# A change to a kernel

A Trainium2 kernel in raw Bass. Each change is traced through the code before it is run; then its result is given, and at the end why.

## The inputs

From the reference program:

~~~python
D_MODEL = 2048
BATCH = 1
SEQ = 256
DEPTH = 2
D_MIX = D_MODEL
EPS = 1e-6
SWA_HEAD_DIM = 64
SWA_HEADS = D_MIX // 2 // SWA_HEAD_DIM
SWA_KV_HEADS = 4
SWA_GROUP = SWA_HEADS // SWA_KV_HEADS
SWA_WIDTH = SWA_HEADS * SWA_HEAD_DIM
SWA_KV_WIDTH = SWA_KV_HEADS * SWA_HEAD_DIM
WINDOW = 128
ROT_DIM = SWA_HEAD_DIM // 4
ROPE_THETA = 500000.0
SG_WIDTH = D_MIX // 4
SG_GROUPS = 8
SG_GROUP_DIM = SG_WIDTH // SG_GROUPS
SG_CHUNK = 128
GLA_HEADS = 4
GLA_WIDTH = D_MIX // 4
GLA_DV = GLA_WIDTH // GLA_HEADS
GLA_DK = GLA_DV // 2
GLA_KEY_WIDTH = GLA_HEADS * GLA_DK
GLA_GATE_RANK = 16
GLA_GATE_TAU = 16.0
GLA_CHUNK = 64
IN_SIZES = (SWA_WIDTH, SWA_KV_WIDTH, SWA_KV_WIDTH,
            SG_WIDTH, SG_WIDTH,
            GLA_KEY_WIDTH, GLA_KEY_WIDTH, GLA_WIDTH,
            GLA_GATE_RANK,
            D_MIX)
IN_PROJ_WIDTH = SWA_WIDTH + 2 * SWA_KV_WIDTH + 2 * SG_WIDTH + 2 * GLA_KEY_WIDTH + GLA_WIDTH + GLA_GATE_RANK + D_MIX
CHUNK = 64
Q_BLOCK = 128
HA = 8
HB = 4
def setup_inputs(seed=0):
    out = dict(first_inputs(seed))
    for name, value in second_inputs(seed + 1).items():
        if name != "x":
            out[name + "_2"] = value
    return out
def setup_inputs(seed=0):
    import zlib
    import numpy as np
    out = dict(_drawn_inputs(seed))
    spreads = {}
    factors = {'swa_sinks': 7.861,
     'sg_ln_g': 6.328,
     'sg_ln_b': 8.0,
     'gla_b_gate': 3.141,
     'gla_norm_g': 2.973,
     'attn_norm_2': 3.655,
     'q_a_norm_2': 8.0,
     'kv_a_norm_2': 8.0,
     'lambda_q1_2': 7.929,
     'lambda_q2_2': 3.064,
     'lambda_k2_2': 3.648,
     'diff_subln_2': 5.616,
     'rel_bias_2': 7.268,
     'final_norm_2': 2.797}
    for name, (base, spread) in spreads.items():
        noise = np.random.default_rng([zlib.crc32(name.encode()), seed]).standard_normal(out[name].shape)
        drawn = base * np.exp(spread * noise) if base else spread * noise
        out[name] = __import__('jax').numpy.asarray(drawn.astype(out[name].dtype))
    for name, factor in factors.items():
        out[name] = (out[name] * factor).astype(out[name].dtype)
    return out
~~~

## The kernel

This version passes the check below. Parts that the changes do not touch are left out, as marked.

~~~python
from contextlib import ExitStack
import math
import numpy as np
import concourse.bass as bass
from concourse import mybir
F32 = mybir.dt.float32
F32R = mybir.dt.float32r
I32 = mybir.dt.int32
ACT = mybir.ActivationFunctionType
ALU = mybir.AluOpType
AX = mybir.AxisListType
P = 128
TOK = 2
D = 2048
KC = D // P
# ... lines 16 to 22 left out
COLS = 512
LINE = 512
HD = 64
QH, KVH = 16, 4
C_Q, C_K, C_V, C_SU, C_SV, C_CQ, C_CK, C_CV, C_CG, C_Z = 0, 1024, 1280, 1536, 2048, 2560, 2816, 3072, 3584, 3600
W1 = 5648
SGG, SGD = 8, 64
# ... lines 30 to 34 left out
HA, NOPE, ROPE, VA = 8, 128, 64, 128
# ... lines 36 to 38 left out
CONST_COLS = {}
# ... lines 40 to 85 left out
class Tally:
    def __init__(self):
        self.n = {}
    def __call__(self, sem, by=1):
        self.n[sem.name] = self.n.get(sem.name, 0) + by
        return self.n[sem.name]
    def so_far(self, sem):
        return self.n.get(sem.name, 0)
class Job:
    def __init__(self, name, w, chunks, ncols, width, lhs, col0=0, lhs0=0, evac="act", swept=False,
                 pinned=False):
        self.name, self.w, self.chunks, self.width, self.lhs = name, w, chunks, width, lhs
        self.kind = name.rstrip("01")
        self.layer = int(name[len(self.kind)])
        self.tiles = ncols // width
        self.col0, self.lhs0, self.evac, self.swept, self.pinned = col0, lhs0, evac, swept, pinned
        self.turns = self.tiles - pinned
        per = max(1, GROUP // width) if width >= 256 else chunks
        self.groups = [(k, min(per, chunks - k)) for k in range(0, chunks, per)]
    def steps(self):
        tiles, groups = range(self.tiles), range(len(self.groups))
        return [(i, j) for j in groups for i in tiles] if self.swept else [(i, j) for i in tiles for j in groups]
def build(nc, io):
    ctx = ExitStack()
    with ctx:
# ... lines 111 to 129 left out
        K = {n: cst[:, a:a + w] for n, (a, w) in CONST_COLS.items()}
# ... lines 131 to 163 left out
        sgwT = at("sgwT", [P, SGG, P], F32, A1.end)
# ... lines 165 to 177 left out
        sgln = A1("sgln", [P, 2, COLS])
# ... lines 179 to 188 left out
        oc = gle[:, :, :, :].rearrange("p a b n -> p (a b n)")
# ... lines 190 to 195 left out
        kv = A2("kv", [P, TOK, HA * (NOPE + VA)])
        probs2 = A2("probs2", [P, 2, COLS])
# ... lines 198 to 221 left out
        junk_m = A2m("junk_m", [P, COLS])
        A3 = Area(hT_at)
        frow = A3("frow", [P, D])
        fx = A3("fx", [P, TOK, D])
        assert A3.end <= hT_at + 2 * 4 * KC * 2 * P
# ... lines 227 to 230 left out
        def sem(name):
            return ctx.enter_context(nc.semaphore(name))
        raw_landed = [sem(f"raw_landed{i}") for i in range(RAW_SLOTS)]
        class S:
            x_landed = sem("x_landed")
            const_landed = sem("const_landed")
            pinned_copied = sem("pinned_copied")
            positions_landed = sem("positions_landed")
            small_landed = sem("small_landed")
            rows_landed = sem("rows_landed")
            out_stored = sem("out_stored")
            hi_ready = sem("hi_ready")
            group_read = sem("group_read")
            group_multiplied = sem("group_multiplied")
            act_evacuated = sem("act_evacuated")
            dve_evacuated = sem("dve_evacuated")
            act_bank_filled = sem("act_bank_filled")
            act_bank_drained = sem("act_bank_drained")
# ... lines 249 to 282 left out
            out_scaled = sem("out_scaled")
# ... lines 284 to 289 stand in the diff
            rope_padded = sem("rope_padded")
# ... lines 291 to 299 left out
        def mod_group(l, block, part):
            src = io["w_modT"][l, block * P:(block + 1) * P, part * GROUP:(part + 1) * GROUP]
# ... lines 302 to 304 left out
        def pace(total, steps):
            return [(s + 1) * total // steps - s * total // steps for s in range(steps)]
        def plan(*parts, mods=()):
# ... lines 308 to 318 left out
            for step, (_, _, times) in enumerate(steps):
# ... lines 320 to 323 left out
                while loaded <= min(step + AHEAD, len(steps) - 1):
                    job, q, _ = steps[loaded]
                    i, j = job.steps()[q]
                    k0, cnt = job.groups[j]
                    c0 = job.col0 + i * job.width
# ... lines 329 to 334 left out
        QUARTERS = 4
        QC = KC // QUARTERS
        hT = (hT_hi, hT_lo)
        def quarter_mods(l, q):
            return [(l, part * KC + q * QC + k, h) for k in range(QC) for part in range(2) for h in range(2)]
        def gate_mods(l):
            return [(l, 2 * KC + k, h) for k in range(KC) for h in range(2)]
        mods_first = [mod_group(*m) for m in quarter_mods(0, 0)]
        mods = [m for q in range(1, QUARTERS) for m in quarter_mods(0, q)] + gate_mods(0)
# ... lines 344 to 351 stand in the diff
                  (Job("rest1", w, KC, rest, rest // 6, hT, col0=3 * COLS), pace(16, 48)),
                  (Job("z1", w, KC, D, COLS, hT, col0=C_Z), pace(16, 32)),
                  (Job("out1", io["w_out"][1], KC, D, COLS, hT, evac="dve"), ())]
        for l in range(DEPTH):
            w = io["w_in_2"][l]
            tile = W2 // 8
            parts += [(job, ()) for job in (
                Job(f"c2{l}", w, KC, 2 * tile, tile, hT),
                Job(f"in2{l}", w, KC, tile, tile, hT, col0=2 * tile),
                Job(f"uq{l}", io["w_uq_2"][l], 3, HA * (NOPE + ROPE), COLS, (cT_hi, cT_lo)),
                Job(f"ukv{l}", io["w_ukv_2"][l], 1, HA * (NOPE + VA), COLS, (cT_hi, cT_lo), lhs0=3),
                Job(f"rest2{l}", w, KC, 5 * tile, tile, hT, col0=3 * tile),
                *[Job(f"{name}{l}", io["w_o_2"][l, k0 * P:(k0 + cnt) * P], cnt, D, COLS, hT, lhs0=k0, evac="dve")
                  for name, k0, cnt in (("oa", 0, 8), ("ob", 8, 4), ("oc", 12, 4))],
                *[job for h in range(2) for job in (
                    Job(f"up{l}{h}", io["w_up_2"][l], KC, UPC, COLS, hT, col0=h * UPC),
                    Job(f"down{l}{h}", io["w_down_2"][l, h * UPC:(h + 1) * UPC], UPC // P, D, COLS, (uT_hi, uT_lo), evac="dve"))])]
        plan(*parts, mods=mods)
# ... lines 370 to 397 left out
        def ahead(jobs_):
            groups = list(each_group(jobs_))
            upto = 0
            for q, group in enumerate(groups):
                end = min(q + AHEAD + 1, len(groups))
                yield (*group, [(job, j, L) for job, i, j, L in groups[upto:end]])
                upto = end
# ... lines 405 to 407 left out
        def finish(steps):
            for _ in steps:
                pass
        def shares(weights):
            return [sum(weights[:k + 1]) / sum(weights) for k in range(len(weights))]
        class Walk:
            def __init__(self, *steps):
                self.steps, self.at = steps, 0
            def upto(self, L):
                while self.at < L:
                    for s_ in self.steps:
                        next(s_)
                    self.at += 1
# ... lines 421 to 426 left out
        def pinned(job, i):
# ... lines 428 to 435 left out
        class Mixer:
# ... lines 437 to 444 left out
            def slots(self):
                return (len(self.prep) + 1) // 2 + len(self.groups) + self.lag
        def repeat(ap, times):
            return ap.unsqueeze(1).broadcast_to([ap.shape[0], times, ap.shape[-1]])
# ... lines 449 to 464 left out
        swa = Mixer(QH, HD, HD ** -0.5, (probs[:, 0], probs[:, 1], probs_more), probsT, padded=lambda l: (S.swa_padded, 2 * (l + 1)))
        swa.q = lambda h: q1T[:, h // 2]
        swa.k = lambda h: k1T[:, h // (QH // KVH)]
        swa.scores = lambda t, hs: paired(swa, t, hs)
        swa.v = lambda h, kk: proj[:, kk, C_V + (h // 4) * HD:C_V + (h // 4 + 1) * HD]
        swa.prep = head_pairs(proj, C_Q, P, P, QH // 2, q1T)
        swa.prep += [(halves(k1T, h), [keys2[t][:, (h + a) * P:(h + a + 1) * P] for a in range(2) for t in range(TOK)])
                     for h in range(0, KVH, 2)]
        swa.masks = lambda t, hs: [(0, len(hs), repeat(K["swa"][:, (1 - t) * P:], len(hs)))]
        swa.out = lambda t, hs: proj[:, t, C_Q + hs[0] * HD:C_Q + (hs[-1] + 1) * HD].rearrange("p (h d) -> p h d", d=HD)
# ... lines 475 to 504 left out
        dif.masks = lambda t, hs: [(j, j + 2, repeat(bias_d[:, hs[j] // 2, (1 - t) * P:], 2)) for j in range(0, len(hs), 2)]
        dif.out = lambda t, u: proj2[:, t, C_QB + (u // 2) * P:C_QB + (u // 2 + 1) * P]
        chk = Mixer(4, P, P ** -0.5, (probs2[:, 0], probs2[:, 1]), probs2T)
# ... lines 508 to 517 left out
        def early(v, lev, all_of_it=False):
            if lev > LEVELS:
# ... lines 520 to 531 stand in the diff
        ROWS1 = 3
        ROWS2 = 4
        def rows_value(block, l, part=None):
            if block == 1:
                return 16 * ROWS1 * (l + 1)
            return 16 * (ROWS1 * DEPTH + ROWS2 * l + (2 if part == "first" else ROWS2))
        def mix1(l):
            return jobs["z0" if l == 0 else "rest1"].L + 2, jobs[f"z{l}"].L + 31, mix1_slots(l)
        def mix_mla(l):
            return jobs[f"rest2{l}"].L + 2, jobs[f"rest2{l}"].L + 28, [1] * (1 + mla.slots())
        def mix_dif(l):
            return jobs[f"rest2{l}"].L + 28, jobs[f"oa{l}"].L + 8, [1] * (dif.slots() + 2)
        def mix_chk(l):
            return jobs[f"oa{l}"].L + 8, jobs[f"ob{l}"].L + 5, [1] * (1 + chk.slots())
        def rstd_value(l, k):
            return 4 * DEPTH + 4 * l + k + 1
        def x_complete(eng, l, half):
            if half == 1:
                eng.wait_ge(S.dve_evacuated, jobs[f"oc{l}"].E + 4)
            elif l:
                eng.wait_ge(S.dve_evacuated, jobs[f"down{l - 1}1"].E + 4)
# ... lines 553 to 555 left out
        def _(sp):
            sp.dma_start(c_row[:].rearrange("p c n -> p (c n)"), io["c"][0].partition_broadcast(P)).then_inc(S.const_landed, 16)
            sp.dma_start(cst[:, 0:CONST_FIRST], io["const"][:, 0:CONST_FIRST]).then_inc(S.const_landed, 16)
            sp.dma_start(cols1[:], io["cols1"]).then_inc(S.const_landed, 16)
            sp.dma_start(x[:], io["x"][0].rearrange("(t p) n -> p t n", p=P)).then_inc(S.x_landed, 16)
# ... lines 561 to 570 left out
            for k, (t, half) in enumerate(((0, 0), (0, 1), (1, 1))):
                c = slice(half * GROUP, (half + 1) * GROUP)
                sp.wait_ge(S.final_ready, k + 1)
                sp.dma_start(io["out"][0, t * P:(t + 1) * P, c], fx[:, t, c]).then_inc(S.out_stored, 16)
            sp.wait_ge(S.out_stored, 64)
        @block.gpsimd
        def _(pool):
            n = Tally()
            def rsqrt(cnt, at=0):
                pool.wait_ge(S.var_ready, n(S.var_ready))
                pool.tensor_tensor(stat[:, 8 + at:8 + at + cnt], stat[:, at:at + cnt], minus_half[:, 0:cnt], ALU.pow
                                   ).then_inc(S.rstd_ready, 1)
            pool.memset(minus_half[:], -0.5).then_inc(S.pool_step, 1)
            pool.wait_ge(S.pool_step, 1)
            pool.dma_start(stat[:, 32:34].bitcast(I32), io["positions"]).then_inc(S.positions_landed, 16)
# ... lines 586 to 589 left out
            rsqrt(2)
            pool.wait_ge(S.group_multiplied, jobs["ind0"].L)
            for dst, src in ((cst[:, CONST_FIRST:], io["const"][:, CONST_FIRST:]), (cols2[:], io["cols2"]),
                             (sinks[:], io["swa_sinks"].partition_broadcast(P)),
                             (gnorm[:], io["gla_norm_g"].partition_broadcast(P)),
                             (gup[:], io["gla_w_gate_up"].rearrange("l r n -> r l n")),
                             (levels[:], io["levels"])):
                pool.dma_start(dst, src).then_inc(S.small_landed, 16)
            for l in range(DEPTH):
                if l:
                    pool.wait_ge(S.x_ready, 4 * l)
                    pool.memset(k1T[HD:P, :, 0], 0.0).then_inc(S.swa_padded, 1)
                    pool.wait_ge(S.swa_padded, 2 * l + 1)
                    pool.memset(k1T[0:HD, :, 1], 0.0).then_inc(S.swa_padded, 1)
                    pool.wait_ge(S.swa_padded, 2 * l + 2)
                pool.dma_start(sgln[:, 0], io["sg_ln_g"][l].partition_broadcast(P)).then_inc(S.rows_landed, 16)
# ... lines 606 to 614 stand in the diff
                x_complete(pool, l, 0)
                pool.memset(krT[ROPE:P, 0], 0.0).then_inc(S.rope_padded, 1)
# ... lines 617 to 619 left out
                pool.dma_start(lam4[:], io["lambdas"][l].partition_broadcast(P)).then_inc(S.rows_landed, 16)
                pool.dma_start(bias_d[:], io["diff_bias"].rearrange("p (h k) -> p h k", h=4)).then_inc(S.rows_landed, 16)
                rsqrt(2)
                rsqrt(4, 4)
# ... lines 624 to 628 left out
                pool.dma_start(bias_c[:], io["rel"][l]).then_inc(S.rows_landed, 16)
                pool.dma_start(subln[:], io["diff_subln_2"][l].partition_broadcast(P)).then_inc(S.rows_landed, 16)
                rsqrt(8)
                rsqrt(2)
            pool.wait_ge(S.group_multiplied, jobs["down11"].L)
            pool.dma_start(frow[:], io["final_norm_2"].partition_broadcast(P)).then_inc(S.rows_landed, 16)
            rsqrt(2)
        @block.scalar
        def _(act):
# ... lines 638 to 704 left out
            def split_bank(dst, b, scale=None, bias=None, layer=None):
                act.wait_ge(S.act_bank_filled, n(S.act_bank_filled))
                if layer is not None:
                    act.wait_ge(S.hcol_ready, QUARTERS * layer + 2 * b // QC + 1)
# ... lines 709 to 712 left out
                if scale is None:
                    act.activation(hf[:, u % 2].rearrange("p c n -> p (c n)"), src, ACT.Copy).then_inc(S.act_bank_drained, 1)
                    act.wait_ge(S.act_bank_drained, n.so_far(S.act_bank_filled))
                else:
                    for c in range(2):
# ... lines 718 to 721 left out
                        a.then_inc(S.act_bank_drained if c else S.act_step, 1)
                    act.wait_ge(S.act_step, n(S.act_step))
                    act.wait_ge(S.act_bank_drained, n.so_far(S.act_bank_filled))
# ... lines 725 to 731 left out
            def squares_of(job, i, junk):
                act.wait_ge(S.dve_evacuated, job.E + i + 1)
                square_sums(i, x, junk)
# ... lines 735 to 744 left out
            def split(job, b):
# ... lines 746 to 748 left out
                elif job.kind == "c2":
                    split_bank(hT_hi, b, cols2[:, l, 0:KC])
                elif job.kind == "uq":
                    split_bank(cT_hi, b, cols2[:, l, 32:36])
                elif job.kind == "up":
                    split_bank(hT_hi, b, cols2[:, l, KC:2 * KC])
                else:
                    split_bank(hT_hi, b)
            def wide():
                prev = None
                for job, i, j, L, splits in ahead(order):
# ... lines 760 to 766 left out
                        split(*turn)
# ... lines 768 to 780 stand in the diff
                            out_squares(job, i)
# ... lines 782 to 784 left out
            def parts_copy(parts, width=COLS, scale=1.0):
                act.wait_ge(S.act_bank_filled, n(S.act_bank_filled))
                b = 6 + (n.so_far(S.act_bank_filled) - 1) % 2
                for p0, p1, dst in parts:
# ... lines 789 to 792 left out
                a.then_inc(S.act_bank_drained, 1)
            def attention(m):
                for i, (parts, sources) in enumerate(m.prep):
                    parts_copy(parts, len(sources) * P)
                    if i % 2 or i == len(m.prep) - 1:
                        yield
                for s in range(len(m.groups) + m.lag):
                    g = s - m.lag + 1
                    if 0 <= g < len(m.groups):
                        bank_copy(m.probsT[:, g % 2])
                    if s < len(m.groups):
                        t, hs = m.groups[s]
                        nk, r = (t + 1) * P, s % 4
                        act.wait_ge(S.neg_max_ready, n(S.neg_max_ready))
                        for j in range(len(hs)):
                            e = m.e(s)[:, j]
                            a = act.activation(e, e, ACT.Exp, bias=smax[:, r, j:j + 1], accum_out=ssum[:, r, j:j + 1])
                            if j < len(hs) - 1:
                                link(a)
                        a.then_inc(S.probs_ready, 1)
                    yield
            f = lambda ap: ap.rearrange("p k n -> p (k n)")
            def gla(l):
# ... lines 816 to 821 left out
                act.activation(f(gle[:, 0]), f(gle[:, 0]), ACT.Ln, bias=K["ones"][:, 0:1]).then_inc(S.gla_ln, 1)
# ... lines 823 to 830 left out
                for _ in range(3):
                    yield
            def mixers1(l):
                if l == 0:
                    d = jobs["ind0"]
                    act.wait_ge(S.group_multiplied, d.L + d.tiles * len(d.groups))
                    for t in range(TOK):
                        a = act.activation(proj[:, t, d.turns * d.width:C_Z], ps[:, bank(d, d.turns, t), 0:d.width], ACT.Copy)
                    a.then_inc(S.pinned_copied, 1)
                    act.wait_ge(S.dve_evacuated, d.E + 6)
                    u = proj[:, :, C_SU:C_CQ]
# ... lines 842 to 848 stand in the diff
                act.wait_ge(S.lam_in, l + 1)
                act.activation(stat[:, 48:50], stat[:, 48:50], ACT.Exp).then_inc(S.lam_exp, 1)
                yield
                yield from attention(mla)
            def dif_steps():
                yield from attention(dif)
                yield
                yield
            def chk_steps():
                yield
                yield from attention(chk)
# ... lines 860 to 865 left out
            walk = Walk(wide())
            for l in range(DEPTH):
# ... lines 868 to 885 left out
                first, last, slots = mix1(l)
                walk.spread(first, last, mixers1(l), slots)
            walk.upto(jobs["c20"].L)
            act.wait_ge(S.small_landed, 16 * 6)
            for l in range(DEPTH):
                c2, oc_, up = (jobs[name] for name in (f"c2{l}", f"oc{l}", f"up{l}0"))
# ... lines 892 to 898 stand in the diff
                    squares_of(jobs[f"down{l - 1}1"], 3, probs2[:, 0])
                walk.upto(c2.L + 18)
                act.wait_ge(S.act_step, n.so_far(S.act_step))
                act.wait_ge(S.act_evacuated, c2.E + 2)
                for j, (t, c0, c1) in enumerate(((0, C_CQ2, C_CKV), (1, C_CQ2, C_CKV), (0, C_CKV, C_KR), (1, C_CKV, C_KR))):
                    act.activation(kv[:, 0, 0:c1 - c0], proj2[:, t, c0:c1], ACT.Square, accum_out=stat[:, 4 + j:5 + j]
                                   ).then_inc(S.squares_ready, 1)
                    act.wait_ge(S.squares_ready, n(S.squares_ready))
                first, last, slots = mix_mla(l)
                walk.spread(first, last, mla_steps(l), slots)
                first, last, slots = mix_dif(l)
# ... lines 910 to 917 stand in the diff
            act.wait_ge(S.columns_ready, 1)
            act.activation(fx[:, 1, 0:GROUP], fx[:, 1, 0:GROUP], ACT.Copy, scale=stat[:, 9:10]).then_inc(S.late_ready, 1)
            act.wait_ge(S.late_ready, 1)
            act.dma_start(io["out"][0, P:2 * P, 0:GROUP], fx[:, 1, 0:GROUP]).then_inc(S.out_stored, 16)
        @block.vector
        def _(dve):
# ... lines 924 to 1001 left out
            def wide():
                prev = None
                for job, i, j, L, splits in ahead(order):
# ... lines 1005 to 1016 left out
                    last = len(job.groups) - 1
                    if prev and (j == min(2 if job.kind == "out" else 1, last) or job.swept):
                        evacuate(*prev)
                        prev = None
# ... lines 1021 to 1024 left out
                    if j == last:
                        prev = (job, i) if job.evac == "dve" and not pinned(job, i) else None
                        if job.kind == "out" and i == job.tiles - 1 or job.name == "down11" and i == job.tiles - 1:
                            evacuate(*prev)
                            prev = None
# ... lines 1030 to 1032 left out
            def final_columns(i, t):
                dve.wait_ge(S.rows_landed, 16 * (ROWS1 * DEPTH + ROWS2 * DEPTH + 1))
# ... lines 1035 to 1059 left out
            def x_variance(parts=D // COLS):
                dve.wait_ge(S.squares_ready, n(S.squares_ready, TOK * parts))
                sum_tiles(parts)
            def sum_tiles(parts=D // COLS):
                link(dve.tensor_reduce(stat[:, 0:2], stat[:, 16:24].rearrange("p (t n) -> p t n", t=TOK)[:, :, 0:parts],
                                       AX.X, ALU.add))
                variance([(0, 2, D)])
            def rstd():
                dve.wait_ge(S.rstd_ready, n.so_far(S.var_ready))
            def rotate(heads_at, cos, sin, half, tmp, out_at=None):
# ... lines 1070 to 1073 left out
                dve.tensor_tensor(c, t2, cos, ALU.mult)
                link(dve.tensor_tensor(d, t1, sin, ALU.mult))
# ... lines 1076 to 1084 stand in the diff
                    if s_ >= m.lag:
                        out(m, s_ - m.lag)
                    yield
            def softmax(m, l, g):
# ... lines 1089 to 1093 left out
                if m is swa:
# ... lines 1095 to 1121 left out
            def rotation1(l):
# ... lines 1123 to 1128 left out
                for t in range(TOK):
                    qk = proj[:, t, 0:heads * HD].rearrange("p (h d) -> p h d", d=HD)
                    cos, sin = repeat(cs1[:, 0, t], heads), repeat(cs1[:, 1, t], heads)
                    link(rotate(lambda a, b: qk[:, :, a:b], cos, sin, HALF, tmp))
                for t in range(TOK):
                    k = proj[:, t, C_K:C_V].rearrange("p (h d) -> p h d", d=HD).unsqueeze(2).broadcast_to([P, KVH, 2, HD])
# ... lines 1135 to 1141 stand in the diff
                else:
                    dve.wait_ge(S.gelu_ready, 1)
                for t in range(TOK):
                    link(dve.bn_stats(bn[:, t], v[:, t]))
                    link(dve.bn_aggr(stat[:, 24 + 2 * t:26 + 2 * t], bn[:, t]))
                    a = dve.tensor_scalar(stat[:, t:t + 1], stat[:, 25 + 2 * t:26 + 2 * t], EPS, None, ALU.add)
                    if t == 0:
                        link(a)
                a.then_inc(S.var_ready, 1)
# ... lines 1151 to 1158 stand in the diff
                    link(dve.tensor_tensor(v[:, t], v[:, t], sgln[:, 0], ALU.mult))
# ... lines 1160 to 1165 stand in the diff
                    for j in range(4):
                        g = 4 * half + j
                        u = proj[:, :, C_SU + g * SGD:C_SU + (g + 1) * SGD]
                        a = dve.scalar_tensor_tensor(out=u, in0=ps[:, b, j * P:(j + 1) * P].rearrange("p (n c) -> p n c", n=TOK),
                                                     scalar=cols1[:, l, 64 + g:65 + g], in1=u, op0=ALU.add, op1=ALU.mult)
                        if j < 3:
                            link(a)
                    drained(a)
                yield
# ... lines 1175 to 1216 left out
            def gla(l):
# ... lines 1218 to 1247 left out
                for t in range(TOK):
                    b = dve_bank()
                    drained(dve.tensor_copy(oc[:, t * COLS:(t + 1) * COLS], ps[:, b]))
                link(dve.tensor_tensor(osq, oc, oc, ALU.mult))
# ... lines 1252 to 1255 left out
                for t in range(TOK):
                    y = proj[:, t, C_CV:C_CV + COLS].rearrange("p (h d) -> p h d", h=GH)
                    link(dve.tensor_tensor(y, oc[:, t * COLS:(t + 1) * COLS].rearrange("p (h d) -> p h d", h=GH),
                                           spread(stat[:, 8 + 4 * t:12 + 4 * t], GDV), ALU.mult))
                    link(dve.tensor_tensor(y, y, repeat(gnorm[:, l], GH), ALU.mult))
                yield
            def mixers1(l):
                if l:
                    yield from rotation1(l)
# ... lines 1265 to 1271 stand in the diff
                dve.wait_ge(S.rows_landed, rows_value(2, l, "first"))
                link(dve.tensor_tensor(lamt[:], lam4[:, 0:2], lam4[:, 2:4], ALU.mult))
# ... lines 1274 to 1276 left out
                for t in range(TOK):
                    q = qm[:, t].rearrange("p (h d) -> p h d", h=HA)
                    cos, sin = K["cos2"][:, 32 * t:32 * t + 32], K["sin2"][:, 32 * t:32 * t + 32]
                    link(rotate(lambda a, b: q[:, :, NOPE + a:NOPE + b], repeat(cos, HA), repeat(sin, HA), 32,
# ... lines 1281 to 1284 left out
                    a = dve.tensor_copy(k_rope[:, t], repeat(kr, 2))
# ... lines 1286 to 1290 left out
            def dif_steps(l, lam_init):
# ... lines 1292 to 1300 left out
                dve.wait_ge(S.rows_landed, rows_value(2, l))
# ... lines 1302 to 1306 left out
            def chk_steps(l):
                dve.wait_ge(S.rows_landed, rows_value(2, l))
# ... lines 1309 to 1346 left out
            walk = Walk(wide())
            for l in range(DEPTH):
# ... lines 1349 to 1354 left out
                first, last, slots = mix1(l)
# ... lines 1356 to 1363 left out
                dve.wait_ge(S.group_read, mod_at[l, 3 * KC - 1, 1] + 1)
# ... lines 1365 to 1375 left out
                dve.wait_ge(S.out_squared, TOK * D // COLS * (l + 1))
# ... lines 1377 to 1385 left out
                else:
                    for i in range(D // COLS):
                        if i == 2:
                            walk.upto(jobs["c20"].L + 1)
# ... lines 1390 to 1392 left out
                dve.wait_ge(S.x_ready, 4 * (l + 1))
# ... lines 1394 to 1400 stand in the diff
                variance([(4, 6, C_CKV), (6, 8, C_KR - C_CKV)])
                first, last, slots = mix_mla(l)
                walk.spread(first, last, mla_steps(l), slots)
# ... lines 1404 to 1407 left out
                first, last, slots = mix_dif(l)
# ... lines 1409 to 1415 stand in the diff
                a = final_columns(3, t)
# ... lines 1417 to 1424 left out
        def _(pe):
            n = Tally()
            def act_bank():
                u = n(S.act_bank_filled) - 1
                if u >= 2:
                    pe.wait_ge(S.act_bank_drained, u - 1)
                return 6 + u % 2
            def dve_bank():
                u = n(S.dve_bank_filled) - 1
# ... lines 1434 to 1441 stand in the diff
                b = act_bank()
                for j, s in enumerate(sources):
                    mm = pe.transpose(ps[0:rows, b, j * P:(j + 1) * P], s, ident)
                mm.then_inc(S.act_bank_filled, 1)
            def multiply(job, i, j, L):
                hi, lo = job.lhs
                T = job.T + i
                if j == 0 and job.swept and i == 2:
                    dve_done()
                elif j == 0 and T >= 2 and not pinned(job, i):
                    before = next(b for b in order if b.T <= T - 2 < b.T + b.turns)
                    if before.kind == "out":
                        pe.wait_ge(S.out_squared, TOK * (before.layer * before.tiles + T - 2 - before.T + 1))
                    pe.wait_ge(S.act_evacuated if before.evac == "act" else S.dve_evacuated,
# ... lines 1456 to 1458 left out
                for c in range(cnt):
# ... lines 1460 to 1462 left out
                    for t in range(TOK):
                        o = ps[:, bank(job, i, t), 0:job.width]
                        a, b = (v[:, k, t * P:(t + 1) * P] for v in (hi, lo))
                        first, last = k0 + c == 0, k0 + c == job.chunks - 1
                        if pinned(job, i):
                            first, last = first and job.kind == "ina", last and job.kind == "ind"
# ... lines 1469 to 1495 left out
            def turn(job, b):
# ... lines 1497 to 1503 left out
                elif kind in ("c2", "up"):
                    last = jobs[f"down{l - 1}1" if kind == "c2" else f"oc{l}"]
                    pe.wait_ge(S.dve_evacuated, last.E + b // 2 + 1)
                elif kind == "uq":
                    pe.wait_ge(S.act_evacuated, jobs[f"c2{l}"].E + 2)
# ... lines 1509 to 1520 left out
            def products():
                for job, i, j, L in each_group(order):
# ... lines 1523 to 1526 left out
                    if job.kind == "down" and i == 0 and j in (0, 14):
# ... lines 1528 to 1531 left out
            walk = Walk(fill, product)
            def spread(first, last, mixer, slots):
                walk.upto(first)
                for share in shares(slots):
                    more = first + int((last - first) * share) - walk.at
                    take(fill, more)
                    next(mixer)
                    take(product, more)
                    walk.at += more
                finish(mixer)
            def attention(m, l):
                for i, (_, sources) in enumerate(m.prep):
# ... lines 1544 to 1549 stand in the diff
                    if s < len(m.groups):
# ... lines 1551 to 1557 stand in the diff
                        o = ps[:, b, 0:len(hs) * nk].rearrange("p (h k) -> p h k", k=nk)
                        for j, w, q, k, first, last in m.scores(t, hs):
                            mm = pe.matmul(o[:, j:j + w], q, k, start=first, stop=last)
                        mm.then_inc(S.dve_bank_filled, 1)
                    copied = n.so_far(S.act_bank_filled)
                    g = s - m.lag + 1
                    if 0 <= g < len(m.groups):
                        pe.wait_ge(S.probs_ready, n(S.probs_ready))
                        e, nk = m.e(g), (m.groups[g][0] + 1) * P
                        transposes([e[:, h, k:k + P] for h in range(e.shape[1]) for k in range(0, nk, P)])
                    g = s - m.lag
                    if g >= 0:
                        t, hs = m.groups[g]
                        b = dve_bank()
                        pe.wait_ge(S.act_bank_drained, copied)
                        for j, h in enumerate(hs):
                            for kk in range(t + 1):
                                i = j * (t + 1) + kk
                                mm = pe.matmul(ps[:, b, j * m.dv:(j + 1) * m.dv], m.probsT[:, g % 2, i * P:(i + 1) * P],
                                               m.v(h, kk), start=kk == 0, stop=kk == t)
# ... lines 1578 to 1587 stand in the diff
                        g = 4 * half + j
                        mm = pe.matmul(ps[:, b, j * P:(j + 1) * P].rearrange("p (n c) -> p n c", n=TOK), sgwT[:, g],
                                       proj[:, :, C_SV + g * SGD:C_SV + (g + 1) * SGD], start=True, stop=True)
                    mm.then_inc(S.dve_bank_filled, 1)
                yield
            def gla(l):
                if l:
                    pe.wait_ge(S.act_evacuated, jobs[f"rest{l}"].E + 6)
                else:
# ... lines 1597 to 1605 stand in the diff
                                   start=True, stop=True)
                mm.then_inc(S.dve_bank_filled, 1)
                yield
                def level(lev):
# ... lines 1610 to 1622 left out
                    for t in range(tiles):
                        for kt in range(2):
                            at = (t * 2 + kt) * 2 * width
                            mm = pe.matmul(ps[:, b, at:at + 2 * width].rearrange("p (v n) -> p v n", v=2),
# ... lines 1627 to 1633 stand in the diff
                yield
                for lev in range(1, LEVELS + 2):
# ... lines 1636 to 1672 left out
            for l in range(DEPTH):
                spread(*mix1(l)[:2], mixers1(l), mix1(l)[2])
                walk.upto(jobs[f"out{l}"].L + 3)
                for i in range(D // COLS):
# ... lines 1677 to 1679 left out
                    pe.matmul(ps[:, b], K["ones"], diag[i % 2], start=True, stop=True).then_inc(S.dve_bank_filled, 1)
# ... lines 1681 to 1692 left out
def kernel(**inputs):
# ... lines 1694 to 1709 left out
    io, sent = {}, {}
    for name, v in arrays.items():
        v = np.ascontiguousarray(v)
        sent[f"in_{name}"] = v
        io[name] = nc.dram_tensor(f"in_{name}", v.shape, mybir.dt.from_np(v.dtype), kind="ExternalInput").ap()
    io["out"] = nc.dram_tensor("out_0", (1, TOK * P, D), F32, kind="ExternalOutput").ap()
    build(nc, io)
    return run(nc, [sent], core_ids=[0]).results[0]["out_0"]
~~~

## The check

Each version is built for the chip and then run in the instruction-level simulator with its race detector on. The run must end, and the outputs must be finite and agree with the reference within bounds. A version can fail by a data race, a semaphore race, a deadlock, NaN or inf, wrong values, a read of memory that it has not written, or a refusal by the build. The simulator fills memory that was never written with NaN and refuses most reads of bytes that still belong to an earlier tile. The race detector takes semaphore waits and drains, with what follows from them, as order. Queue order serves between TensorE's matmuls and transposes, except in the row-tile case below; on another engine it does not order a compute instruction's write after an earlier compute instruction's read, whatever the distance. It also counts as data races, when nothing orders them, two engines on one PSUM bank and 32-partition quadrant, reads included; two matmuls from different row tiles of one tiling mode into one bank and quadrant; and two Pool instructions in which different Q7 cores both read or both write the same 16 partitions, the cores being counted from each operand's start partition. A wait on an engine's compute instruction covers its earlier compute instructions. Most reads of SBUF or PSUM bytes last written under another tensor's name are refused, padding included.

## Change 1, to the kernel above

~~~diff
--- before.py
+++ after.py
@@ -284,6 +284,7 @@
             columns_ready = sem("columns_ready")
             late_ready = sem("late_ready")
             v_ready = sem("v_ready")
+            spatial_masked = sem("spatial_masked")
             diag_ready = sem("diag_ready")
             ang_ready = sem("ang_ready")
             swa_padded = sem("swa_padded")
@@ -344,8 +345,8 @@
         mods += [m for q in range(QUARTERS) for m in quarter_mods(1, q)] + gate_mods(1)
         w = io["w_in"][0]
         parts = [(Job(f"in{'abcd'[q]}0", w[q * QC * P:(q + 1) * QC * P], QC, C_Z, C_Z // 8, hT, lhs0=q * QC,
-                    evac="dve" if q else "act", pinned=True), pace(16, 13) if q < QUARTERS - 1 else pace(12, 16)) for q in range(QUARTERS)]
-        parts += [(Job("z0", w, KC, D, COLS, hT, col0=C_Z), pace(20, 11) + pace(10, 20)),
+                    evac="dve" if q else "act", pinned=True), pace(16, 13) if q < QUARTERS - 1 else pace(14, 16)) for q in range(QUARTERS)]
+        parts += [(Job("z0", w, KC, D, COLS, hT, col0=C_Z), [2, 2] + pace(13, 9) + pace(11, 18)),
                   (Job("out0", io["w_out"][0], KC, D, COLS, hT, evac="dve"), pace(32, 32))]
         w, rest = io["w_in"][1], C_Z - 3 * COLS
         parts += [(Job("in1", w, KC, 3 * COLS, COLS, hT, swept=True), [0] + pace(22, 16)),
@@ -520,12 +521,13 @@
                 return v[:, :, 0:P]
             return v if all_of_it else halves_of(v, lev)[0]
         GLA_SLOTS = 3 + LEVELS + 1 + 3
-        SPATIAL_SLOTS = 4
+        def spatial_slots(l):
+            return 4 if l else 2
         SWA_PREP = (len(swa.prep) + 1) // 2
         def mix1_slots(l):
             if l:
-                return [1] * (1 + swa.slots() + SPATIAL_SLOTS + GLA_SLOTS)
-            local = [0.3] + [0.6] * SWA_PREP + [0.5] * (swa.slots() - SWA_PREP) + [1, 2, 1, 1.5]
+                return [1] * (1 + swa.slots() + spatial_slots(l) + GLA_SLOTS)
+            local = [0.3] + [0.6] * SWA_PREP + [0.5] * (swa.slots() - SWA_PREP) + [0.8, 1.2]
             linear = [0.7, 1, 2] + [1.6] * (LEVELS + 1) + [1, 2, 1.5]
             assert len(linear) == GLA_SLOTS
             return local + linear
@@ -606,9 +608,12 @@
                 pool.dma_start(sgln[:, 1], io["sg_ln_b"][l].partition_broadcast(P)).then_inc(S.rows_landed, 16)
                 if l:
                     rsqrt(2)
+                if l == 0:
+                    rsqrt(2)
                 pool.wait_ge(S.neg_max_ready, len(swa.groups) * l + 1)
                 pool.dma_start(sgwT[:], io["sg_wT"][l]).then_inc(S.rows_landed, 16)
-                rsqrt(2)
+                if l:
+                    rsqrt(2)
                 rsqrt(8)
                 rsqrt(2)
             for l in range(DEPTH):
@@ -768,13 +773,13 @@
                     for group in splits[1:]:
                         hi(*group)
                     last = len(job.groups) - 1
-                    if prev and (j == min(1, last) or job.swept):
+                    if prev and (j == min(5 if job.kind == "c2" else 1, last) or job.swept):
                         evacuate(*prev)
                         prev = None
                     if job.kind == "out" and i and j == 1:
                         out_squares(job, i - 1)
-                    if i and j == min(3, last) and (job.kind == "oc" or job.kind == "down" and job.name[-1] == "1"):
-                        squares_of(job, i - 1, probs2[:, 0] if job.kind == "oc" else junk_m[:])
+                    if i and j == 3 and job.kind == "down" and job.name[-1] == "1":
+                        squares_of(job, i - 1, junk_m[:])
                     if j == last:
                         prev = (job, i) if job.evac == "act" and not pinned(job, i) else None
                         if job.kind == "out" and i == job.tiles - 1:
@@ -842,7 +847,7 @@
                     act.activation(u, u, ACT.Gelu_apprx_tanh).then_inc(S.gelu_ready, 1)
                 yield
                 yield from attention(swa)
-                for _ in range(SPATIAL_SLOTS):
+                for _ in range(spatial_slots(l)):
                     yield
                 yield from gla(l)
             def mla_steps(l):
@@ -892,7 +897,7 @@
                 walk.upto(c2.L + 2)
                 if l == 0:
                     for i in range(D // COLS):
-                        walk.upto(c2.L + 2 + i)
+                        walk.upto(c2.L + 7 + i)
                         act.wait_ge(S.x_ready, 4 * (DEPTH - 1) + i + 1)
                         square_sums(i, x, probs2[:, 0])
                 else:
@@ -910,8 +915,9 @@
                 walk.spread(first, last, dif_steps(), slots)
                 first, last, slots = mix_chk(l)
                 walk.spread(first, last, chk_steps(), slots)
-                walk.upto(up.L + 2)
-                squares_of(oc_, 3, probs2[:, 0])
+                for i in range(D // COLS):
+                    walk.upto(up.L + 2 + i)
+                    squares_of(oc_, i, kv[:, 1, 0:COLS])
             walk.upto(state["L"])
             squares_of(jobs["down11"], 3, junk_m[:])
             act.wait_ge(S.rstd_ready, rstd_value(DEPTH, 0))
@@ -1076,9 +1082,12 @@
                 out_at = out_at or heads_at
                 dve.tensor_tensor(out_at(0, half), a, b, ALU.subtract)
                 return dve.tensor_tensor(out_at(half, 2 * half), c, d, ALU.add)
-            def attention(m, l):
+            def attention(m, l, meanwhile=()):
+                meanwhile = iter(meanwhile)
                 for i in range((len(m.prep) + 1) // 2):
+                    next(meanwhile, None)
                     yield
+                finish(meanwhile)
                 for s_ in range(len(m.groups) + m.lag):
                     if s_ < len(m.groups):
                         softmax(m, l, s_)
@@ -1135,7 +1144,7 @@
                     r = dve.tensor_copy(keys2[t].rearrange("p (h a d) -> p h a d", h=KVH, a=2), k)
                 r.then_inc(S.rotated, 1)
                 yield
-            def spatial(l):
+            def spatial_norm(l):
                 v = proj[:, :, C_SV:C_SV + COLS]
                 if l:
                     dve.wait_ge(S.act_evacuated, jobs[f"rest{l}"].E + 3)
@@ -1151,8 +1160,7 @@
                 n(S.var_ready)
                 yield
                 rstd()
-                dve.wait_ge(S.rows_landed, rows_value(1, l))
-                dve.tensor_tensor(sgwT[:], sgwT[:], repeat(K["tril"], SGG), ALU.mult)
+                dve.wait_ge(S.rows_landed, rows_value(1, l) - 16)
                 for t in range(TOK):
                     link(dve.tensor_scalar(v[:, t], v[:, t], stat[:, 24 + 2 * t:25 + 2 * t], stat[:, 8 + t:9 + t],
                                            ALU.subtract, ALU.mult))
@@ -1160,6 +1168,13 @@
                     a = dve.tensor_tensor(v[:, t], v[:, t], sgln[:, 1], ALU.add)
                     a.then_inc(S.v_ready, 1)
                 yield
+            def spatial_mask(l):
+                dve.wait_ge(S.rows_landed, rows_value(1, l))
+                dve.tensor_tensor(sgwT[:], sgwT[:], repeat(K["tril"], SGG), ALU.mult).then_inc(S.spatial_masked, 1)
+            def spatial(l):
+                if l:
+                    yield from spatial_norm(l)
+                spatial_mask(l)
                 yield
                 for half in range(2):
                     b = dve_bank()
@@ -1265,7 +1280,7 @@
                 else:
                     dve.wait_ge(S.small_landed, 16 * 6)
                     yield
-                yield from attention(swa, l)
+                yield from attention(swa, l, () if l else spatial_norm(l))
                 yield from spatial(l)
                 yield from gla(l)
             def mla_steps(l):
@@ -1394,7 +1409,7 @@
             for l in range(DEPTH):
                 lam_init = 0.8 - 0.6 * math.exp(-0.3 * l)
                 c2, up = jobs[f"c2{l}"], jobs[f"up{l}0"]
-                walk.upto(c2.L + (2 if l else 6))
+                walk.upto(c2.L + (2 if l else 11))
                 x_variance()
                 walk.upto(c2.L + 18)
                 dve.wait_ge(S.squares_ready, n(S.squares_ready, 4))
@@ -1409,7 +1424,7 @@
                 walk.spread(first, last, dif_steps(l, lam_init), slots)
                 first, last, slots = mix_chk(l)
                 walk.spread(first, last, chk_steps(l), slots)
-                walk.upto(up.L + 2)
+                walk.upto(up.L + 6)
                 x_variance()
             walk.upto(state["L"])
             for t in range(TOK):
@@ -1434,8 +1449,6 @@
                 if u >= 2:
                     pe.wait_ge(S.dve_bank_drained, u - 1)
                 return 4 + u % 2
-            def act_done():
-                pe.wait_ge(S.act_bank_drained, n.so_far(S.act_bank_filled))
             def dve_done():
                 pe.wait_ge(S.dve_bank_drained, n.so_far(S.dve_bank_filled))
             def transposes(sources, rows=P):
@@ -1544,6 +1557,7 @@
                     if m is mla and i == m.roped:
                         pe.wait_ge(S.rotated, n(S.rotated))
                     transposes(sources)
+                    prepared = n.so_far(S.act_bank_filled)
                     if i % 2 or i == len(m.prep) - 1:
                         yield
                 for s in range(len(m.groups) + m.lag):
@@ -1551,7 +1565,7 @@
                         t, hs = m.groups[s]
                         nk = (t + 1) * P
                         if s == 0:
-                            act_done()
+                            pe.wait_ge(S.act_bank_drained, prepared)
                             if m.padded:
                                 pe.wait_ge(*m.padded(l))
                         b = dve_bank()
@@ -1578,10 +1592,11 @@
                         mm.then_inc(S.dve_bank_filled, 1)
                     yield
             def spatial(l):
-                for _ in range(SPATIAL_SLOTS - 1):
+                for _ in range(spatial_slots(l) - 1):
                     yield
                 dve_done()
                 pe.wait_ge(S.v_ready, TOK * (l + 1))
+                pe.wait_ge(S.spatial_masked, l + 1)
                 for half in range(2):
                     b = dve_bank()
                     for j in range(4):
@@ -1597,9 +1612,11 @@
                     pe.wait_ge(S.dve_evacuated, jobs["ind0"].E + 7)
                 transposes([proj[:, t, C_CG:C_CG + RANK] for t in range(TOK)], RANK)
                 transposes([proj[:, t, C_CQ + kt * P:C_CQ + (kt + 1) * P] for kt in range(2) for t in range(TOK)])
-                yield
-                act_done()
+                prepared = n.so_far(S.act_bank_filled)
+                yield
+                pe.wait_ge(S.act_bank_drained, prepared)
                 transposes([proj[:, t, C_CK + kt * P:C_CK + (kt + 1) * P] for kt in range(2) for t in range(TOK)])
+                prepared = n.so_far(S.act_bank_filled)
                 b = dve_bank()
                 for kt in range(2):
                     mm = pe.matmul(ps[:, b, kt * 2 * P:(kt + 1) * 2 * P], gup[:, l, kt * P:(kt + 1) * P], cgT,
@@ -1627,7 +1644,7 @@
                                            k[:, kt, t * P:(t + 1) * P], q[:, :, kt, t * width:(t + 1) * width],
                                            start=True, stop=True)
                     mm.then_inc(S.dve_bank_filled, 1)
-                act_done()
+                pe.wait_ge(S.act_bank_drained, prepared)
                 pe.wait_ge(S.gla_padded, l + 1)
                 level(0)
                 yield
~~~

### Trace

1. Hunks in order.
- New semaphore `spatial_masked`.
- Mod paces for `ind0` and `z0`.
- `spatial_slots(l)` is 2 for l=0 and 4 for l=1, with new local weights.
- Pool: the spatial `rsqrt(2)` moves before the `neg_max_ready` wait when l=0.
- ACT: `c2` tile evacuated at j=5; the `oc` squares leave `wide`.
- ACT: spatial yields follow `spatial_slots(l)`.
- ACT: layer-0 squares at `c2.L + 7 + i`; `oc` squares at `up.L + 2 + i` with junk `kv[:, 1, 0:COLS]`.
- DVE: `attention` takes `meanwhile`; `spatial` splits into norm, mask and products; the sgln wait becomes `rows_value(1, l) - 16`; `x_variance` moves.
- PE: `act_done` goes and `prepared` values replace it; PE waits on `spatial_masked`.

2. Paces. Before: 3·16 + 12 + 20 + 10 = 90. After: 48 + 14 + 4 + 13 + 11 = 90. The `z0` list has 2 + 9 + 18 = 29 entries against 4·8 = 32 steps. Totals agree.

3. Slots. For l=0, DVE `spatial` yields after the mask and after the halves: 2. PE yields once, multiplies, and yields again: 2. ACT yields 2, and the weights are `[0.8, 1.2]`: 2. For l=1, DVE has two yields in the norm plus two: 4. PE has 3 + 1 and ACT has 4. The norm inside `attention` adds no yields of its own, because `next(meanwhile, None)` consumes them. There are (6 + 1) // 2 = 3 prep slots, and the generator ends on the third. Lengths match.

4. Layer 0 norm: can Pool and DVE block each other? DVE waits `gelu_ready` 1, which ACT gives in slot 0 after `d.E + 6`. Those are tiles of width 450 up to column 2700, so C_SV..2560 is complete. DVE then increments `var_ready`; Pool, having issued both sgln DMAs, runs `rsqrt(2)` before its `neg_max_ready` wait. Were that call still behind the wait, `finish(meanwhile)` before the first softmax would make a cycle; the new `if l == 0: rsqrt(2)` prevents it. The number of rsqrts per layer is unchanged, so `rstd_value` holds.

5. Are stat 8:10 still being read by ACT when Pool overwrites them earlier? The printed pinned copy is an unscaled `ACT.Copy` and precedes gelu, whose signal DVE awaits before `var_ready`. The old placement also wrote them inside the z0 span. Readers in the omitted evacuation lines are not visible.

6. The mask. Formerly the mask preceded `v_ready`; now `v_ready` precedes it. PE adds `pe.wait_ge(S.spatial_masked, l + 1)`, and the masking `tensor_tensor` carries one increment per layer. The DVE wait before it is 48 for l=0 and 96 for l=1, all three DMAs per layer. The read of sgwT is ordered.

7. The sgln wait, l=0. `rows_value(1, 0) - 16` = 48 − 16 = 32. Increments: sgln g gives 16, sgln b gives 16, then sgwT 16. Could sgwT contribute before the wait passes? Pool issues it only after `neg_max_ready >= 1`, which the first softmax supplies. In DVE order `finish(meanwhile)` comes before `softmax(m, l, 0)`, so the wait at 32 has already passed. Only the two sgln DMAs can meet it.

8. The sgln wait, l=1. Value: 96 − 16 = 80, starting from 48 after layer 0. Here `yield from attention(swa, l, () if l else spatial_norm(l))` passes nothing, and `spatial_norm(1)` runs after all of swa.
Pool's order is: sgln g DMA, sgln b DMA, `rsqrt(2)`, `wait_ge(S.neg_max_ready, len(swa.groups) * l + 1)`, sgwT DMA, `if l: rsqrt(2)`. The neg_max value arrives at the first layer-1 softmax, so sgwT is issued well before the norm. DVE's `rstd()` even needs the rsqrt that Pool issues after sgwT. So all three DMAs are issued before DVE reaches `wait_ge(rows_landed, 80)`.

9. Does anything complete the sgln DMAs before sgwT starts? The printed Pool waits between them are `var_ready` and `neg_max_ready`; neither depends on `rows_landed`. DVE waits on rows in layer 1 only at this 80 and at 96. Issue from one Pool queue does not help: "DMA: Bandwidth & Descriptors" says completion is not ordered across the 16 DMA engines, and that two in-flight DMAs sharing a semaphore can fill each other's count. From 48, the needed 32 can come from partial counts of all three, while sgln b is unfinished. DVE then reads `sgln[:, 0]` and `sgln[:, 1]`. The old wait of 96 needed every increment and left no ambiguity. The new wait can be met by different increments.

10. `prepared` in attention: it is captured after the last prep transpose, and s=0 waits for that drained count, which covers every prep copy. In `gla` the first value covers CG and CQ before the `cgT` matmul; the second covers CK before `level(0)`. Later bank fills need not be included. Whether an omitted line still calls `act_done` is not shown.

11. `c2` evacuation. `c2` has two tiles of 8 groups. Tile 0 goes out at L+13; PE needs it for T+2 at L+16. Tile 1 goes at `in2` j=1, step L+17, before the upto L+18. ACT squares sit at L+7 to L+10 and DVE variance at L+11; the scale is wanted at L+13. ACT's squares need `x_ready`, already issued by DVE. No cycle.

12. `oc` squares. The positions up.L+2 to L+5 precede the variance at up.L+6 and the first up evacuation near L+9. There are still 8 increments. The junk is SBUF fp32 and legal. PE's mla reads of `kv[:, 1]` come before its oc products, and `dve_evacuated` at `oc.E + i + 1` follows those products. This closes for the printed readers; the overlay map is omitted.

13. Weighing. Paces, slots, mask, prepared counts and the junk move hold up. The fault is the layer-1 wait at 80 with a third DMA in flight on the same semaphore; a semaphore race is the expected report. Data race on sgln is the same defect seen from its bytes and ranks second. A pass would need the detector to take same-queue DMA completions as ordered, which the Trainium skill denies.

Verdict before the run: it fails with a semaphore race (chance of passing: 22 in 100).

### Result

The version failed with a semaphore race.

~~~text
SemaphoreRace: DVE (I-8755) waits for semaphore $115 rows_landed >= 80, which can be met by Pool (I-2518) (incremented it to 64), Pool (I-2519) (incremented it to 80) and also by Pool (I-2519) (incremented it to 80), Pool (I-2523) (incremented it to 96): on hardware the wait may pass after either.
~~~

## Trying a fix

Steps 8 and 9 found it: the DVE wait for 80 counts Pool I-2518 and I-2519, the two layer-1 sgln DMAs, while I-2523, the sgwT DMA, is already issued. Layer 1 must wait for 96; layer 0 keeps 32, which step 7 clears.

~~~diff
--- before.py
+++ after.py
@@ -1161,5 +1161,5 @@
                 yield
                 rstd()
-                dve.wait_ge(S.rows_landed, rows_value(1, l) - 16)
+                dve.wait_ge(S.rows_landed, rows_value(1, l) - (0 if l else 16))
                 for t in range(TOK):
                     link(dve.tensor_scalar(v[:, t], v[:, t], stat[:, 24 + 2 * t:25 + 2 * t], stat[:, 8 + t:9 + t],
~~~

At 96 every increment issued so far is required, so none can stand in for another, and the next rows_landed DMA comes only after the layer-1 mixers, as in the passing kernel. Pool issues sgwT after the first layer-1 softmax and before the rsqrt that DVE awaits, so no deadlock arises. The later wait in spatial_mask is then already met. What remains is a fault hidden behind this one, chiefly the new oc squares writing kv, whose overlay is not printed. Chance of passing: 84 in 100.

The patched version passed the check.

The run confirms that the race is gone and that the check finds no second fault behind it; the patched version was not run on a chip. The patch cures the fault. It gives up, in layer 1 only, the norm's overlap with the `sgwT` landing, since DVE waits for that DMA before reading `sgln`; the layer-1 wait in `spatial_mask` adds nothing. The new `kv` junk and the paces passed only together with the rest.

## Why change 1 failed

The deciding rule is in the message and in the Trainium skill's DMA page: DMAs from one queue are not completed in order, and in-flight DMAs that share a semaphore can fill each other's count. Before the change the wait was for the full total, which needs every increment. A chip could be harmed, since DVE could normalise with an `sgln` row that has not landed; not run there.

The trace in hindsight. The forecast was right. Steps 8 and 9 decided it, and step 7 rightly cleared layer 0, whose wait for 32 the patched version keeps. Step 11's positions (8 groups, L+13, L+16, L+17) and step 12's L+9 rest on the left-out `GROUP` and `W2`; step 5 left the readers of `stat` open, and step 12 the overlay map. The failing run does not settle all of these, but the patched version keeps all of those edits and passes the same check. The call of `act_done` that step 10 left open is settled already by the failing run: the change removes the function, so a call would have stopped the build, and that version was built. The stale `sgln` read ranked second in step 13 is the same defect, and the patched version removes it.

To carry over. When a wait on a shared DMA semaphore is lowered to cover only some of its DMAs, check for every layer each DMA on that semaphore that the wait does not count. It is safe if it is ordered after the wait, as in layer 0 here, or after the completions that the wait counts. If it is ordered after neither, the partial count does not say which transfers landed.
